# A change to a kernel

A Trainium2 kernel in raw Bass. Each change is traced through the code before it is run; then its result is given, and at the end why.

## The inputs

From the reference program:

~~~python
D_MODEL = 1024
BATCH = 1
SEQ = 256
DEPTH = 1
CONV_CH = 512
CONV_WIDTH = 31
N_HEADS = 8
HEAD_DIM = 64
ATTN_W = N_HEADS * HEAD_DIM
MOBA_BLOCK = 256
MOBA_TOPK = 3
Q_CHUNK = 128
N_EXPERTS = 32
TOP_K = 4
D_FF = D_MODEL
SWIGLU_LIMIT = 7.0
SWIGLU_ALPHA = 1.702
MOE_ROWS = 256
N_IN = 2 * CONV_CH + 3 * ATTN_W + 2 * D_MODEL
EPS = 1e-6
kernel_name = "hybrid_conformer_moba_moe_block"
_drawn_inputs = setup_inputs
def setup_inputs(seed: int = 0) -> dict:
    key = jax.random.key(seed)
    ks = jax.random.split(key, 20)
    L, D, C, A, E, F = DEPTH, D_MODEL, CONV_CH, ATTN_W, N_EXPERTS, D_FF
    n = jax.random.normal
    f32 = jnp.float32
    return {
        "x": n(ks[0], (BATCH, SEQ, D), f32),
        "norm1_g": 1.0 + 0.01 * n(ks[1], (L, D), f32),
        "w_in": n(ks[2], (L, D, N_IN), f32) * D ** -0.5,
        "b_gates": 0.01 * n(ks[3], (L, 2 * D), f32),
        "conv_dw": n(ks[4], (L, CONV_WIDTH, C), f32) * CONV_WIDTH ** -0.5,
        "conv_dw_b": 0.01 * n(ks[5], (L, C), f32),
        "conv_ln_g": 1.0 + 0.01 * n(ks[6], (L, C), f32),
        "conv_ln_b": 0.01 * n(ks[7], (L, C), f32),
        "w_conv_out": n(ks[8], (L, C, D), f32) * C ** -0.5,
        "q_norm_g": 1.0 + 0.01 * n(ks[9], (L, HEAD_DIM), f32),
        "k_norm_g": 1.0 + 0.01 * n(ks[10], (L, HEAD_DIM), f32),
        "w_attn_out": n(ks[11], (L, A, D), f32) * A ** -0.5,
        "w_out": n(ks[12], (L, D, D), f32) * D ** -0.5,
        "norm2_g": 1.0 + 0.01 * n(ks[13], (L, D), f32),
        "w_router": n(ks[14], (L, D, E), f32) * D ** -0.5,
        "b_router": 0.01 * n(ks[15], (L, E), f32),
        "w_up_gate": n(ks[16], (L, E, D, 2 * F), f32) * D ** -0.5,
        "b_up_gate": 0.01 * n(ks[17], (L, E, 2 * F), f32),
        "w_down": n(ks[18], (L, E, F, D), f32) * F ** -0.5,
        "b_down": 0.01 * n(ks[19], (L, E, D), f32),
    }
def setup_inputs(seed=0):
    import zlib
    import numpy as np
    out = dict(_drawn_inputs(seed))
    spreads = {}
    factors = {'norm1_g': 2.987,
     'b_gates': 8.0,
     'conv_dw_b': 8.72,
     'conv_ln_g': 68.217,
     'conv_ln_b': 76.35,
     'q_norm_g': 22.674,
     'k_norm_g': 8.0,
     'b_router': 10.332,
     'b_up_gate': 25.768,
     'b_down': 95.153,
     'norm2_g': 12.052}
    for name, (base, spread) in spreads.items():
        noise = np.random.default_rng([zlib.crc32(name.encode()), seed]).standard_normal(out[name].shape)
        drawn = base * np.exp(spread * noise) if base else spread * noise
        out[name] = __import__('jax').numpy.asarray(drawn.astype(out[name].dtype))
    for name, factor in factors.items():
        out[name] = (out[name] * factor).astype(out[name].dtype)
    return out
~~~

## The kernel

This version passes the check below. Parts that the changes do not touch are left out, as marked.

~~~python
import concourse.bass as bass
from concourse import mybir
from contextlib import ExitStack
F32 = mybir.dt.float32
F32R = mybir.dt.float32r
I32 = mybir.dt.int32
U32 = mybir.dt.uint32
ALU = mybir.AluOpType
ACT = mybir.ActivationFunctionType
AX = mybir.AxisListType
P = 128
T = 256
MT = T // P
D = 1024
KD = D // P
# ... lines 16 to 23 left out
FF = 1024
# ... lines 25 to 31 left out
ITEMS = TOPK * T // SLOTS + E
# ... lines 33 to 36 left out
GROUPS = 9
# ... lines 38 to 43 left out
def hybrid_block(nc, x, norm1_g, w_in, b_gates, conv_dw, conv_dw_b, conv_ln_g, conv_ln_b, w_conv_out,
# ... lines 45 to 47 left out
    with ctx:
# ... lines 49 to 55 left out
        UP_EVEN, EVEN_AT = sb_placed("up_even", KD * 2 * FF)
        UP_ODD, ODD_AT = sb_placed("up_odd", KD * 2 * FF)
        DOWN_EVEN, DOWN_AT = sb_placed("down_even", KD * D)
        DOWN_ODD, ODD_DOWN_AT = sb_placed("down_odd", KD * D)
# ... lines 60 to 62 left out
        E_AT = ODD_DOWN_AT + 4 * 4096
        REG_H = sb("reg_h", [P, 2048])
        REG_M = sb("reg_m", [P, 1280])
        REG_R = sb("reg_r", [P, 1152])
        slots = [REG_E, DOWN_EVEN[:, 0:4096], DOWN_EVEN[:, 4096:8192]]
        def part(name, at, column, n):
            return nc.alloc_sbuf_tensor_at(name, [P, n], F32R, offset=at + 4 * column)
        w_lo = [part("w_lo0", E_AT, 0, 4096), part("w_lo1", DOWN_AT, 0, 4096), part("w_lo2", DOWN_AT, 4096, 4096)]
        w_hi = [part("w_hi0", EVEN_AT, 0, 4096), part("w_hi1", EVEN_AT, 4096, 4096)]
# ... lines 72 to 79 stand in the diff
                for i, n in enumerate(("ao_hi", "ao_lo"))]
        def tmp(at, n, **kw):
            v = UP_ODD[:, at:at + n]
            return v.rearrange("p (a b) -> p a b", **kw) if kw else v
        gates = tmp(0, 4096, a=16)
        xg = tmp(0, 2048, a=KD)
        squares = tmp(0, 1024)
        x_squares = tmp(2048, 1024)
        qn = tmp(2048, 1024, a=MT)
# ... lines 89 to 101 left out
        hx = REG_H[:, :].rearrange("p (m d) -> p m d", m=MT)
        uT = REG_U.rearrange("p (k t) -> p k t", k=KD)
        mixT = uT
        def features(m):
            return hx[:, m, :].rearrange("t (f k) -> t k f", k=KD)
# ... lines 107 to 109 left out
        junk2 = REG_R[:, 0:1024]
# ... lines 111 to 129 left out
        epst = sb("epst", [P, 1])
        st = sb("st", [P, 24])
# ... lines 132 to 152 left out
        before = REG_M[0:E, 562:562 + E]
# ... lines 154 to 170 left out
        bank = [ctx.enter_context(nc.psum_tensor(f"bank{i}", [P, 512], F32)) for i in range(8)]
# ... lines 172 to 181 left out
        def sems(names):
            return [sem(n) for n in names.split()]
# ... lines 184 to 191 left out
        first_row = [sem(f"first_row{k}") for k in range(7)]
# ... lines 193 to 196 left out
        act_step, dve_step, pool_step = sems("act_step dve_step pool_step")
# ... lines 198 to 201 left out
        mix_hi, mix_lo, cv_hi, cv_lo, o_hi = sems("mix_hi mix_lo cv_hi cv_lo o_hi")
# ... lines 203 to 207 left out
        gates_ready, mix_ready, out_quarter, out_eighth = sems("gates_ready mix_ready out_quarter out_eighth")
        wr_ready, std2, rstd2, v0_ready, expg, tab_ready = sems("wr_ready std2 rstd2 v0_ready expg tab_ready")
        parts_full, parts_copied, logits_second, counts_full, counts_read = sems("parts_full parts_copied logits_second counts_full counts_read")
# ... lines 211 to 220 left out
        block = ctx.enter_context(nc.Block())
        win = w_in.rearrange("(p k) n -> p k n", k=KD)
        ATT_W, CONV_W, OUT_W = GROUPS, GROUPS + 1, GROUPS + 2
        watt = w_attn_out.rearrange("(k p) n -> p k n", p=P)
        wconv = w_conv_out.rearrange("(k p) n -> p k n", p=P)
        wout = w_out.rearrange("(k p) n -> p k n", p=P)
        def half_source(i, b):
            ks, ns = slice(4 * b, 4 * b + 4), slice(512 * b, 512 * b + 512)
            if i < GROUPS:
# ... lines 230 to 236 stand in the diff
            return w_hi[1 if i > OUT_W else i % 2]
# ... lines 238 to 244 stand in the diff
                return [t[:, :, 256 * b:256 * b + 256] for t in w_whole(i)]
            return w_half(i, b)
        def arrived(eng, i, b):
            eng.wait_ge(half_in[(i - 1) % 2][b], 16 * ((i + 1) // 2))
        U_XT = 0
        U_G = U_XT + 4
        def group_use(i, b):
            return U_G + 2 * i + b
        U_ATT = U_G + 2 * GROUPS
        U_CONV = U_ATT + 4
        U_OUT = U_CONV + 4
        U_U2T = U_OUT + 4
# ... lines 257 to 266 left out
        def full(eng, u):
            eng.wait_ge(bank_full[u % 4], u // 4 + 1)
        def freed(eng, u):
            eng.wait_ge(bank_free[u % 4], u // 4 + 1)
        def used(eng, i):
            full(eng, LAST_USE[i])
        def half_used(eng, i, b):
            if b == 1 or i < 2:
                used(eng, i)
            elif i < GROUPS:
                eng.wait_ge(first_half_used, i - 1)
# ... lines 278 to 287 stand in the diff
                sp.dma_start(hx[:, m, :], x[m * P:(m + 1) * P, :]).then_inc(x_in[m], 16)
            def up_part(a, c, n):
                return (UP_EVEN, UP_ODD)[a][:, n * c:n * c + n]
            def down_part(a, c, n):
                return (DOWN_EVEN, DOWN_ODD)[a][:, n * c:n * c + n]
            def load_up(a, c, e):
                n = 4 * FF
                sp.dma_start(up_part(a, c, n), w_up_gate[e, :, :].rearrange("(p k) n -> p (k n)", k=KD)[:, n * c:n * c + n]
                             ).then_inc(up_in[a][c // 2], 16)
            def load_up_rows(a, first, end, e):
                n = 2 * FF
                sp.dma_start((UP_EVEN, UP_ODD)[a][:, n * first:n * end],
                             w_up_gate[e, :, :].rearrange("(p k) n -> p (k n)", k=KD)[:, n * first:n * end]
                             ).then_inc(up_in[a][first // UPK], 16)
            def load_down(a, first, end, e):
                n = 2 * D
                sp.dma_start((DOWN_EVEN, DOWN_ODD)[a][:, n * first:n * end],
                             w_down[e, :, :].rearrange("(p r) n -> p (r n)", r=KD)[:, n * first:n * end]
                             ).then_inc(down_in[a][0], 16)
            def load_down_columns(a, first, end, e):
                sp.dma_start((DOWN_EVEN, DOWN_ODD)[a][:, first:end],
                             w_down[e, :, :].rearrange("(p r) n -> p (r n)", r=KD)[:, first:end]
                             ).then_inc(down_in[a][0], 16)
            def load_first_row(k, first=0, end=2 * FF):
                n = 2 * FF
                sp.dma_start(UP_EVEN[:, n * k + first:n * k + end],
                             w_up_gate[0, :, :].rearrange("(p k) n -> p (k n)", k=KD)[:, n * k + first:n * k + end]
                             ).then_inc(first_row[k], 16)
            def load_half(i, b):
                if i >= 3:
                    half_used(sp, i - 2, b)
                sp.dma_start(w_half(i, b)[2], half_source(i, b)).then_inc(half_in[(i - 1) % 2][b], 16)
# ... lines 320 to 330 left out
            first = w_whole(0)[2]
            for c in range(4):
                sp.dma_start(first[:, 2 * c:2 * c + 2, 0:256], win[:, 2 * c:2 * c + 2, 0:256]).then_inc(g0_in[c], 16)
            sp.dma_start(first[:, :, 256:512], win[:, :, 256:512]).then_inc(g0_rest, 16)
# ... lines 335 to 340 left out
            sp.dma_start(up_part(0, 3, 4 * FF), w_up_gate[0, :, :].rearrange("(p k) n -> p (k n)", k=KD)[:, 12 * FF:16 * FF]
                         ).then_inc(first_row[6], 16)
# ... lines 343 to 352 left out
            load_first_row(4)
# ... lines 354 to 357 left out
            for b in range(2):
                load_half(OUT_W, b)
# ... lines 360 to 362 left out
            for b in range(2):
                load_half(OUT_W + 1, b)
                load_first_row(b)
            sp.wait_ge(mix_ready, 4)
            load_up_rows(1, 0, 1, 1)
            sp.wait_ge(mix_lo, 4)
            load_down(1, 0, 1, 1)
            out_used(sp, 0)
            load_down(0, 0, 1, 0)
            out_used(sp, 1)
            load_up_rows(1, 1, 2, 1)
            load_down(0, 1, 2, 0)
# ... lines 375 to 386 stand in the diff
            def items_before(t):
                return sp.value_load(cum[0:1, bass.ds(t + T_FIRST, 1)], min_val=1, max_val=ITEMS - 1)
            def fetch_up(a, e, items):
                n = UPK * 2 * FF
                for c in range(UPS):
                    sp.wait_ge(up_done[c], items)
                    sp.dma_start(up_part(a, c, n), w_up_gate[bass.ds(e, 1), :, :].rearrange("e (p k) n -> p (e k n)", k=KD)[:, n * c:n * c + n]
                                 ).then_inc(up_in[a][c], 16)
            def fetch_third_up(a, items):
                n = 2 * FF
                for first, end, c, done in ((0, 1, 0, up_row[0]), (1, 2, 0, up_row[1]), (2, 4, 0, up_done[0]),
                                            (4, 6, 1, up_done[1]), (6, 8, 1, up_done[1])):
                    sp.wait_ge(done, items)
                    sp.dma_start((UP_EVEN, UP_ODD)[a][:, n * first:n * end],
                                 w_up_gate[2, :, :].rearrange("(p k) n -> p (k n)", k=KD)[:, n * first:n * end]
                                 ).then_inc(up_in[a][c], 16)
            def fetch_down(a, e, items):
                n = DOWNK * D
# ... lines 405 to 408 left out
            def fetch_last_up(a, e, items):
                n = 2 * FF
# ... lines 411 to 416 left out
            def fetch_last_down(a, e, items):
                n = 2 * D
# ... lines 419 to 448 left out
        def _(pool):
            nc.gpsimd.memset(ones[:], 1.0).then_inc(pool_step, 1)
            nc.gpsimd.memset(epst[:], EPS).then_inc(pool_step, 1)
# ... lines 452 to 489 left out
        def _(act):
            steps = [0]
            def step(ins):
                steps[0] += 1
                ins.then_inc(act_step, 1)
                act.wait_ge(act_step, steps[0])
            act.dma_start(g1c[:], norm1_g.rearrange("(p k) -> p k", k=KD)).then_inc(g1_in, 16)
            act.wait_ge(pool_const, 1)
            step(nc.scalar.activation(st[:, 2:3], epst[:], ACT.Sqrt))
            for m in range(MT):
                act.wait_ge(x_in[m], 16)
                step(nc.scalar.activation(x_squares, hx[:, m, :], ACT.Square, accum_out=st[:, m:m + 1]))
            nc.scalar.activation(st[:, 2:4], st[:, 0:2], ACT.Sqrt, bias=epst[:], scale=1.0 / D).then_inc(ssx, 1)
            def weights_high(i, b):
# ... lines 504 to 510 left out
                nc.scalar.activation(hi, w, ACT.Identity).then_inc(w_hi_ready, 1)
            weights_high(0, 1)
            for half in range(2):
                act.wait_ge(u_ready, half + 1)
                ks = slice(4 * half, 4 * half + 4)
                nc.scalar.activation(u_r[0][half], uT[:, ks, :], ACT.Identity).then_inc(u_hi_ready, 1)
            for b in range(2):
                weights_high(1, b)
            full(act, U_G + 1)
            nc.scalar.activation(aT[:, 2:4, :], bank[(U_G + 1) % 4][:].rearrange("p (a b) -> p a b", a=2),
                                 ACT.Identity).then_inc(bank_free[(U_G + 1) % 4], 1)
            for b in range(2):
                weights_high(2, b)
            for b in range(2):
                u = U_G + 2 + b
                full(act, u)
# ... lines 527 to 530 left out
            for i, t in enumerate((qn, kn)):
                for m in range(MT):
                    u = U_G + 4 + 2 * i + m
                    full(act, u)
                    nc.scalar.activation(t[:, m, :], bank[u % 4][:], ACT.Identity).then_inc(q_copied, 1)
                    for h in range(HEADS):
                        c = i * 16 + m * 8 + h
                        o = m * 512 + h * HD
                        ins = nc.scalar.activation(squares[:, o:o + HD], bank[u % 4][:, h * HD:(h + 1) * HD],
                                                   ACT.Square, accum_out=ssqk[:, c:c + 1])
                    ins.then_inc(bank_free[u % 4], 1)
                    freed(act, u)
                    weights_high(4 + i, m)
            nc.scalar.activation(rqk[:], ssqk[:], ACT.Sqrt, bias=epst[:], scale=1.0 / HD).then_inc(qk_std, 1)
            for m in range(MT):
                u = U_G + 8 + m
                full(act, u)
                nc.scalar.activation(vv[:, m, :], bank[u % 4][:], ACT.Identity).then_inc(bank_free[u % 4], 1)
                weights_high(6, m)
            def gate_bank(b, func):
                u = group_use(5, b)
                full(act, u)
                for c in range(2):
                    k = 2 * b + c
                    ins = nc.scalar.activation(gates[:, k, :], bank[u % 4][:, c * T:(c + 1) * T], func, bias=bgc[:, k:k + 1])
                ins.then_inc(bank_free[u % 4], 1)
            for i in range(16):
                if i == 1:
                    act.wait_ge(par_ready, 4)
                    for j in range(4):
                        t, m = divmod(j, 2)
                        act.wait_ge(qkT_full, j + 1)
                        nc.scalar.activation((qT, kT)[t][:, :, m * P:(m + 1) * P], bank[4 + j][:].rearrange("p (a b) -> p a b", a=4),
                                             ACT.Identity, scale=(qg, kg)[t]).then_inc(qkT_ready, 1)
                h = i - EXPS
                if 0 <= h < HEADS:
                    act.wait_ge(nmx_ready, 2 * h + 2)
                    s = sc[h % 3]
                    nc.scalar.activation(s[:, 0:P], s[:, 0:P], ACT.Exp, bias=nmx[:, h % 2, 0:1], scale=-1.0,
                                         accum_out=sm[:, h % 2, 0:1]).then_inc(exp_done, 1)
                    nc.scalar.activation(s[:, P:3 * P], s[:, P:3 * P], ACT.Exp, bias=nmx[:, h % 2, 1:2], scale=-1.0,
                                         accum_out=sm[:, h % 2, 1:2]).then_inc(exp_done, 1)
                h = i - EXPS - 1
                if 0 <= h < HEADS:
                    act.wait_ge(rsm_ready, h + 1)
                    s = sc[h % 3]
                    nc.scalar.activation(s[:, 0:P], s[:, 0:P], ACT.Identity, scale=rsm[:, h % 2, 0:1]).then_inc(p_scaled, 1)
                    nc.scalar.activation(s[:, P:3 * P], s[:, P:3 * P], ACT.Identity, scale=rsm[:, h % 2, 1:2]).then_inc(p_scaled, 1)
                h = i - EXPS - 2
                if 0 <= h < HEADS:
# ... lines 581 to 583 left out
                    nc.scalar.activation(pT[h % 2], T_BANK[:, 0:384].rearrange("p (a b) -> p a b", a=3),
                                         ACT.Identity).then_inc(t_read, 1)
                c, odd = divmod(i - EXPS - 4, 2)
                if 0 <= c < KC and not odd:
                    act.wait_ge(pv_done, 2 * c + 2)
                    nc.scalar.activation(ao_r[0][:, c, :], O_BANK[:, 0:T], ACT.Identity).then_inc(o_hi, 1)
                if i % 4 >= 2 and i < 12:
                    gate_bank(2 * (i // 4) + i % 2, ACT.Identity)
# ... lines 592 to 597 left out
            for b in range(6):
                freed(act, group_use(5, b))
# ... lines 600 to 604 left out
            nc.scalar.activation(st[:, 8:10], VAR_BANK[:, 0:MT], ACT.Sqrt, bias=epst[:], scale=1.0 / CC).then_inc(conv_std, 1)
            for c in range(KC):
                if c % 2 == 0:
                    act.wait_ge(norm_ready, c // 2 + 1)
                nc.scalar.activation(cv[:, c, :], xc[:, c, :], ACT.Silu, bias=lnb[:, c:c + 1], scale=lng[:, c:c + 1]).then_inc(cT_ready, 1)
            for b in range(2):
                act.wait_ge(cT_ready, 2 * b + 2)
                nc.scalar.activation(cv_r[0][:, 2 * b:2 * b + 2, :], cv[:, 2 * b:2 * b + 2, :], ACT.Identity).then_inc(cv_hi, 1)
            weights_high(CONV_W, 1)
            full(act, U_ATT + 3)
            for b in range(2):
                weights_high(OUT_W, b)
            for b in range(4):
# ... lines 618 to 638 stand in the diff
                if m == 0:
                    turned_half(0)
            act.wait_ge(parts_full, 1)
            turned_half(1)
            nc.scalar.activation(mx[:, 0, 0:1], epst[:], ACT.Exp)
            act.wait_ge(v0_ready, 1)
            for m in range(MT):
                nc.scalar.activation(gt4[:, m, :], top[:, m, 0, 0:TOPK], ACT.Exp, bias=st[:, 16 + m:17 + m],
                                     accum_out=st[:, 18 + m:19 + m]).then_inc(expg, 1)
            for m in range(MT):
                nc.scalar.activation(ev[:, m, :], lg[:, m, 0:E], ACT.Exp, bias=st[:, 16 + m:17 + m]).then_inc(expg, 1)
            act.wait_ge(gt_full, 1)
            nc.scalar.activation(gT[:], GT, ACT.Identity).then_inc(gt_copied, 1)
# ... lines 652 to 655 left out
            with act.Fori(0, items) as n:
                act.wait_ge(clip_ready, n + 1)
                nc.scalar.activation(ACT_B, ACT_A, ACT.Sigmoid, scale=ALPHA).then_inc(sigm_ready, 1)
                act.wait_ge(hotT_ready, n + 2)
                act.wait_ge(scattered, n + 1)
                for half, done in enumerate((down_left, down_done[DOWNS - 1])):
                    act.wait_ge(done, n + 1)
                    r = slice(half * 64, half * 64 + 64)
                    nc.scalar.activation(ys[0:64, half, :], YB[r, :], ACT.Identity, scale=gslot[r, :]).then_inc(y_high, 1)
            for half, done in enumerate((scattered_left, scattered)):
                act.wait_ge(done, items + 1)
                nc.scalar.activation(outs[:, 0, 512 * half:512 * half + 512], acc[half][:], ACT.Identity).then_inc(out_first, 1)
# ... lines 668 to 670 left out
        def _(dve):
# ... lines 672 to 676 left out
            def step(ins):
                dve.wait_ge(dve_step, done(ins))
            nc.vector.memset(hotT[:].bitcast(F32), 0.0).then_inc(hotT_ready, 1)
            dve.wait_ge(g1_in, 16)
            for b in range(4):
                u = U_XT + b
                full(dve, u)
# ... lines 684 to 686 left out
                if b == 0:
                    dve.wait_ge(ssx, 1)
                    nc.vector.reciprocal(st[:, 4:6], st[:, 2:4]).then_inc(rstd_ready, 1)
            for b in range(4):
                freed(dve, U_XT + b)
            dve.wait_ge(rstd_row, 1)
            for half in range(2):
                ks = slice(4 * half, 4 * half + 4)
                nc.vector.tensor_tensor(uT[:, ks, :], xg[:, ks, :], RSTD_BANK[:, 0:T].unsqueeze(1).to_broadcast([P, 4, T]),
                                        ALU.mult).then_inc(u_ready, 1)
            step(nc.vector.tensor_copy(rstd_c, RSTD_BANK[:, 0:T]))
# ... lines 698 to 702 left out
            for half in range(2):
                dve.wait_ge(u_ready, half + 1)
                dve.wait_ge(u_hi_ready, half + 1)
                ks = slice(4 * half, 4 * half + 4)
                nc.vector.tensor_tensor(u_r[1][half], uT[:, ks, :], u_r[0][half].bitcast(F32), ALU.subtract).then_inc(u_lo_ready, 1)
            full(dve, U_G)
# ... lines 709 to 721 left out
            def taps(first, end, channels=range(KC)):
                for w in range(first, end):
# ... lines 724 to 735 left out
            for b in range(2):
                for u in (U_G + b, U_G + 2 + b):
                    freed(dve, u)
# ... lines 739 to 761 left out
            for i, t in enumerate((qn, kn)):
# ... lines 763 to 774 left out
            for h in range(HEADS + 1):
                if h < HEADS:
# ... lines 777 to 781 left out
                    for j, part in enumerate((slice(0, P), slice(P, 3 * P))):
                        nc.vector.tensor_tensor_reduce(s[:, part], dist[:, part], S_BANKS[h % 2][:, part], slope, LARGEST,
# ... lines 784 to 799 left out
            def channel_sums(out, t):
                step(nc.vector.tensor_tensor(out[:, 0:2, :], t[:, 0:2, :], t[:, 2:4, :], ALU.add))
# ... lines 802 to 809 left out
            step(nc.vector.scalar_tensor_tensor(xc, MEAN_BANK[:, 0:T].unsqueeze(1).to_broadcast([P, KC, T]), -1.0 / CC, cv,
                                                ALU.mult, ALU.add))
            step(nc.vector.tensor_tensor(sq, xc, xc, ALU.mult))
# ... lines 813 to 817 left out
            nc.vector.reciprocal(st[:, 10:12], st[:, 8:10]).then_inc(conv_rstd, 1)
# ... lines 819 to 823 left out
            def att_mix(b):
                u = U_ATT + b
                full(dve, u)
                nc.vector.tensor_tensor(mixT[:, 2 * b:2 * b + 2, :], bank[u % 4][:].rearrange("p (a b) -> p a b", a=2),
                                        gates[:, 8 + 2 * b:10 + 2 * b, :], ALU.mult).then_inc(bank_free[u % 4], 1)
            freed(dve, LAST_USE[GROUPS - 1])
# ... lines 830 to 837 left out
            weights_low(OUT_W, 0)
            def mix_add(b):
                u = U_CONV + b
                full(dve, u)
                if b >= 1:
                    dve.wait_ge(mix_ready, b)
                nc.vector.tensor_tensor(prod, bank[u % 4][:].rearrange("p (a b) -> p a b", a=2),
                                        gates[:, 2 * b:2 * b + 2, :], ALU.mult).then_inc(bank_free[u % 4], 1)
                freed(dve, u)
                freed(dve, U_ATT + b)
# ... lines 848 to 855 stand in the diff
            mix_low(0)
            mix_add(2)
            mix_low(1)
            weights_low(OUT_W, 1)
            mix_add(3)
            mix_low(2)
            mix_low(3)
            for b in range(2):
                weights_low(OUT_W + 1, b)
            def add_to_h(n, m):
                u = U_OUT + 2 * n + m
                full(dve, u)
                hs = hx[:, m, n * 512:(n + 1) * 512]
                nc.vector.tensor_tensor(hs, hs, bank[u % 4][:], ALU.add).then_inc(bank_free[u % 4], 1)
            def build_hot(slot, e):
                for m in range(MT):
                    nc.vector.tensor_scalar(hot[:, m, :], slot, pos[:, m, e], st[:, 6 + m:7 + m], ALU.is_equal, ALU.mult).then_inc(hot_built, 1)
            def build_rest(slot, e):
                for m in range(MT):
                    nc.vector.tensor_scalar(hotg[:, m, :].rearrange("p (r s) -> p r s", r=REP),
                                            slot.unsqueeze(1).to_broadcast([P, REP, SLOTS]),
                                            pos[:, m, e], None, ALU.is_equal).then_inc(rest_built, 1)
                    nc.vector.tensor_scalar(gcur[:, m:m + 1], gate[:, m, e], 1.0, None, ALU.mult).then_inc(rest_built, 1)
            def build_sel(e):
                nc.vector.tensor_scalar(sel[:], quarter_of[:], pick[:, e], None, ALU.mult).then_inc(sel_ready, 1)
            done(nc.vector.memset(lg[:, :, E:E + 4], -LARGEST))
# ... lines 882 to 900 stand in the diff
            dve.wait_ge(small_in, 32)
            def biased(m, logits):
                return nc.vector.scalar_tensor_tensor(lg[:, m, 0:E], logits, st[:, 6 + m:7 + m], brt[:], ALU.mult, ALU.add)
            def largest(m):
                step(nc.vector.max(top[:, m, 0, :], lg[:, m, 0:E]))
                step(nc.vector.match_replace(kept[:, m, :], top[:, m, :, 0:4], lg[:, m, :], LARGEST))
            def choose(m):
                nc.vector.tensor_tensor(msk[:, m, :], kept[:, m, 0:E], lg[:, m, 0:E], ALU.not_equal).then_inc(tab_ready, 1)
            full(dve, U_LOG)
            biased(0, bank[U_LOG % 4][:, 0:E]).then_inc(bank_free[U_LOG % 4], 1)
            freed(dve, U_LOG)
            largest(0)
            copy_parts(1)
            choose(0)
            dve.wait_ge(logits_second, 1)
            step(biased(1, bank[U_LOG % 4][:, E:2 * E]))
            largest(1)
            choose(1)
            nc.vector.tensor_scalar(st[:, 16:18], top[:, :, 0, 0], -1.0, None, ALU.mult).then_inc(v0_ready, 1)
            full(dve, U_TAB)
# ... lines 921 to 924 left out
            freed(dve, U_TAB)
            build_hot(iota[:, 1:1 + SLOTS], slice(0, 1))
# ... lines 927 to 932 left out
            step(nc.vector.tensor_reduce(exp_col[:, 0:1], steps_over[:], AX.X, ALU.add))
            nc.vector.tensor_copy(cum[0:1, T_LEAD:T_LEAD + 1], exp_col[0:1, 0:1]).then_inc(lead_ready, 1)
            dve.wait_ge(expg, 2 * MT)
            step(nc.vector.reciprocal(st[:, 18:20], st[:, 18:20]))
            for m in range(MT):
                nc.vector.scalar_tensor_tensor(gate[:, m, :], ev[:, m, :], st[:, 18 + m:19 + m], msk[:, m, :], ALU.mult, ALU.mult).then_inc(gate_ready, 1)
# ... lines 939 to 946 left out
            full(dve, U_WIDE)
            w = bank[U_WIDE % 4][0:E, 0:1]
            step(nc.vector.scalar_tensor_tensor(key[:, 0:1], exp_col[:, 1:2], -2.0, w, ALU.add, ALU.subtract))
            step(nc.vector.tensor_scalar(key[:, 1:2], w, float(WIDE_EVERY), WIDE_FIRST + 0.5, ALU.mult, ALU.add))
            dve.wait_ge(wide_ready, 1)
            step(nc.vector.tensor_scalar(key[:, 2:3], key[:, 1:2], key[:, 0:1], wide[:], ALU.subtract, ALU.mult))
            nc.vector.tensor_tensor(key[:, 3:4], key[:, 2:3], key[:, 0:1], ALU.add).then_inc(bank_free[U_WIDE % 4], 1)
            freed(dve, U_WIDE)
            full(dve, U_KEYS)
            step(nc.vector.tensor_scalar(before[:], bank[U_KEYS % 4][0:E, 0:E], key[:, 3:4], None, ALU.is_lt))
            step(nc.vector.tensor_reduce(turn[:], before[:], AX.X, ALU.add))
            nc.vector.tensor_scalar(at_turn[:], iota[0:E, 0:E + 1], turn[:], None, ALU.is_equal).then_inc(bank_free[U_KEYS % 4], 1)
            full(dve, U_TURN)
            nc.vector.tensor_copy(by_turn[:], bank[U_TURN % 4][0:E, 0:2]).then_inc(turn_copied, 1)
            nc.vector.tensor_copy(cum[0:1, T_ORDER:T_ORDER + E], bank[U_TURN % 4][0:1, 64:64 + E]).then_inc(order_ready, 1)
            full(dve, U_ENDS)
            nc.vector.tensor_scalar(past, iota[0:E, 0:ITEMS], bank[U_ENDS % 4][0:E, 0:1], None, ALU.is_ge).then_inc(bank_free[U_ENDS % 4], 1)
            full(dve, U_ITEMS)
# ... lines 965 to 967 left out
            step(nc.vector.tensor_tensor(trow, iota[0:1, 0:ITEMS], ib[0:1, 128:128 + ITEMS], ALU.subtract))
# ... lines 969 to 978 left out
            with dve.Fori(0, items) as n:
# ... lines 980 to 1001 left out
                for half in range(2):
                    r = slice(half * 64, half * 64 + 64)
# ... lines 1004 to 1006 left out
            for half, done in enumerate((scattered_left, scattered)):
# ... lines 1008 to 1010 left out
        def _(pe):
            mm = nc.tensor.matmul
            def claim(u):
                if u >= 4:
                    freed(pe, u - 4)
# ... lines 1016 to 1031 left out
            def rstd_broadcast():
                pe.wait_ge(rstd_ready, 1)
                for m in range(MT):
                    ins = mm(RSTD_BANK[:, m * P:(m + 1) * P], st[:, 4 + m:5 + m].to_broadcast([P, P]), ident[:], start=True, stop=True)
                ins.then_inc(rstd_row, 1)
            def product3(o, lhs, rhs, n, ks=None, before=None):
                for k in ks or range(n):
                    if before and k % 2 == 0:
                        before(k)
                    for i, (a, b) in enumerate(((0, 0), (0, 1), (1, 0))):
                        ins = mm(o, lhs(a, k), rhs(b, k), start=(k == 0 and i == 0), stop=(k == n - 1 and i == 2))
                return ins
            def split(i, b):
                pe.wait_ge(w_lo_ready, 2 * i + b)
            def product3_by_part(o, lhs, rhs, n, low):
                for a, b in ((0, 0), (1, 0), (0, 1)):
                    if a == 1:
                        split(0, 1)
# ... lines 1050 to 1064 left out
            def channel_group_bank(i, b, before=None):
                split(i, b)
# ... lines 1067 to 1069 left out
                for c in range(2):
                    ch = 2 * b + c
                    ins = product3(bank[u % 4][:, c * T:(c + 1) * T], lambda a, k: w[a][:, k, ch * P:(ch + 1) * P],
                                   feature, KD, before=before if c == 0 else None)
                ins.then_inc(bank_full[u % 4], 1)
            claim(U_G)
            for c in range(2):
                for k in range(KD):
                    if c == 0 and k % 2 == 0:
                        freed(pe, U_XT + k // 2)
# ... lines 1080 to 1086 left out
            channel_group_bank(1, 0, lambda k: split(1, k // 4))
# ... lines 1088 to 1093 left out
            def half_products(o, lhs, rhs, b, clear, ks=range(KD // 2)):
                for k in ks:
                    for i, (x, y) in enumerate(((0, 0), (0, 1), (1, 0))):
                        ins = mm(o, lhs(x, k), rhs(y, k), start=(clear and k == 0 and i == 0),
                                 stop=(b == 1 and k == KD // 2 - 1 and i == 2), skip_group_check=True)
                return ins
            def token_group(i, base):
                for b in range(2):
                    split(i, b)
                    w = w_half(i, b)
                    for m in range(MT):
# ... lines 1105 to 1107 left out
                        ins = half_products(bank[u % 4][:], lambda a, k: u_r[a][b][:, k, m * P:(m + 1) * P],
# ... lines 1109 to 1113 left out
            def channel_group(i, after):
                for b in range(2):
                    split(i, b)
                    w = w_half(i, b)
                    for c in range(KC):
                        u = group_use(i, c // 2)
                        if b == 0 and c % 2 == 0:
                            claim(u)
                        ins = half_products(bank[u % 4][:, c % 2 * T:(c % 2 + 1) * T], lambda a, k: w[a][:, k, c * P:(c + 1) * P],
                                            lambda a, k: u_r[a][b][:, k, :], b, b == 0 and c % 2 == 0)
                        if b == 1 and c % 2 == 1:
                            ins.then_inc(bank_full[u % 4], 1)
                        elif b == 0 and c == KC - 1:
# ... lines 1127 to 1144 stand in the diff
                token_group(i, U_G + 2 * i)
            def head(h):
                q0 = (h % 2) * HD
                return slice(q0, q0 + HD), h // 2
            def scores(c):
                pair = [head(h) for h in (2 * c, 2 * c + 1)]
                if c == 0:
                    pe.wait_ge(qkT_ready, 4)
                else:
                    pe.wait_ge(nmx_ready, 4 * c)
                for i, (r, _) in enumerate(pair):
                    mm(S_BANKS[i][:, 0:P], qT[r, c, 0:P], kT[r, c, 0:P], start=True, stop=True)
                for i, (r, _) in enumerate(pair):
# ... lines 1158 to 1165 left out
            def attend(c):
# ... lines 1167 to 1171 left out
                for i, r in enumerate(pair):
                    mm(O_BANK[r, 0:P], v[i][0], pT[i][:, 0, :], start=True, stop=True)
                for i, r in enumerate(pair):
                    mm(O_BANK[r, P:T], v[i][0], pT[i][:, 1, :], start=True, stop=False)
                for i, r in enumerate(pair):
# ... lines 1177 to 1184 left out
            def between(i):
# ... lines 1186 to 1193 left out
                if 0 <= c < KC and not odd:
                    if c == 0:
                        freed(pe, U_G + 8)
                        freed(pe, U_G + 9)
# ... lines 1198 to 1200 left out
            def branch(i, base, src, b, before=None, after=None):
                if b % 2 == 0:
                    split(i, b // 2)
                w = w_half(i, b // 2)
                u = base + b
                claim(u)
                for c in range(2):
                    ch = 2 * (b % 2) + c
                    ins = product3(bank[u % 4][:, c * T:(c + 1) * T], lambda a, k: w[a][:, k, ch * P:(ch + 1) * P],
                                   lambda a, k: src[a][:, k, :], KC, before=before if c == 0 else None)
# ... lines 1211 to 1223 left out
            def conv_scale():
                pe.wait_ge(conv_rstd, 1)
                for m in range(MT):
                    ins = mm(VAR_BANK[:, T + m * P:T + (m + 1) * P], st[:, 10 + m:11 + m].to_broadcast([P, P]), ident[:], start=True, stop=True)
                ins.then_inc(rstd_full, 1)
            conv_mean()
            pe.wait_ge(o_read, KC)
            branch(ATT_W, U_ATT, ao_r, 0)
            branch(ATT_W, U_ATT, ao_r, 1, after=conv_variance)
            branch(ATT_W, U_ATT, ao_r, 2, after=conv_scale)
# ... lines 1234 to 1249 stand in the diff
                for b in range(2):
                    u = U_U2T + 2 * m + b
                    claim(u)
                    for j in range(4):
                        k = 4 * b + j
                        ins = nc.tensor.transpose(bank[u % 4][:, j * P:(j + 1) * P], features(m)[:, k, :], ident[:])
                    ins.then_inc(bank_full[u % 4], 1)
            def logit_parts(m, b):
                freed(pe, U_U2T + 2 * m + b)
                for q in range(4):
                    k = 4 * b + q
                    ins = mm(PARTS[m][q * E:(q + 1) * E, 0:P], wr[:, k, :], u2T[:, k, :],
                             start=(b == 0), stop=(b == 1), skip_group_check=True)
                return ins
# ... lines 1264 to 1275 stand in the diff
            transpose_h(1)
            pe.wait_ge(pool_const, 14)
            pe.wait_ge(parts_copied, 1)
            claim(U_LOG)
            mm(bank[U_LOG % 4][:, 0:E], parts[:, 0, :], pick[:], start=True, stop=True).then_inc(bank_full[U_LOG % 4], 1)
            clear(0)
            logit_parts(1, 0)
            logit_parts(1, 1).then_inc(parts_full, 1)
            clear(1)
# ... lines 1285 to 1287 left out
            def gather(o):
                for m in range(MT):
                    for q in range(REP):
                        ins = mm(o[q * SLOTS:(q + 1) * SLOTS, 0:256], hot[:, m, :], hx[:, m, 256 * q:256 * q + 256],
# ... lines 1292 to 1298 left out
            def bias(n):
                pe.wait_ge(sel_ready, n + 1)
                mm(UP[:], sel[:], bup[:], start=True, stop=False, skip_group_check=True)
            freed(pe, U_U2T + 2)
            pe.wait_ge(bup_in, 64)
            bias(0)
# ... lines 1305 to 1309 left out
            freed(pe, U_LOG)
# ... lines 1311 to 1316 left out
            def rank_experts():
                freed(pe, U_WIDE)
                claim(U_KEYS)
                mm(bank[U_KEYS % 4][0:E, 0:E], key[:, 3:4].to_broadcast([E, E]), ident[0:E, 0:E], start=True, stop=True).then_inc(bank_full[U_KEYS % 4], 1)
            def order_experts():
                freed(pe, U_KEYS)
# ... lines 1323 to 1337 left out
            def list_tiles():
# ... lines 1339 to 1341 left out
                freed(pe, U_ENDS)
# ... lines 1343 to 1349 left out
            def scatter(n):
                for half, done in enumerate((scattered_left, scattered)):
                    pe.wait_ge(y_ready, 2 * n + 1 + half)
                    for m in range(MT):
                        ins = mm(acc[2 * m + half][:], hotT[:, m, :], ys[:, half, :], start=False, stop=False, skip_group_check=True)
                    ins.then_inc(done, 1)
            def up_landed(a, c, pair):
                return 16 * pair + ((32, 16), (64, 48))[a][c]
            def tile(n, a, pair, first=False, last=False):
                if last:
                    pe.wait_ge(clip_ready, n)
                    pe.wait_ge(lin_ready, n)
                    bias(n)
                pe.wait_ge(xt_ready, n + 1)
                for k in range(KD):
# ... lines 1365 to 1371 stand in the diff
                        ins = mm(UP[q * SLOTS:(q + 1) * SLOTS, :], XT[:, k, :], up_columns(a, k, q),
                                 start=False, stop=(k == KD - 1), skip_group_check=True)
                    if k % UPK == UPK - 1:
                        ins.then_inc(up_done[k // UPK], 1)
                    elif first and k < 2:
                        ins.then_inc(up_row[k], 1)
                    if first and k in table_steps:
                        table_steps[k]()
                pe.wait_ge(hotT_ready, n + 1)
# ... lines 1381 to 1387 left out
                if first:
                    pe.wait_ge(gt_copied, 1)
                gather(ROWS)
                def next_bias():
                    pe.wait_ge(clip_ready, n + 1)
                    pe.wait_ge(lin_ready, n + 1)
                    bias(n + 1)
# ... lines 1395 to 1400 left out
                for r, half in order:
# ... lines 1402 to 1404 left out
                    ins = mm(YB[row:row + SLOTS, :], actT[:, r, :], down[a][:, r, half * 512:(half + 1) * 512],
                             start=(r < 2), stop=(r >= KD - 2), skip_group_check=True)
# ... lines 1407 to 1409 left out
            def tiles_of(e, a, pair, last=False):
                first = pe.value_load(cum[0:1, bass.ds(e, 1)], min_val=0, max_val=ITEMS - 1)
                end = pe.value_load(cum[0:1, bass.ds(e + 1, 1)], min_val=1, max_val=ITEMS - 1)
                with pe.Fori(first, end) as n:
                    tile(n, a, pair, last=last)
            end = pe.alloc_register("first_end")
            with pe.Fori(0, end) as n:
                tile(n, 0, 0, first=True)
                pe.wait_ge(cum_ready, 1)
                pe.reg_load(end, cum[0:1, 1:2])
            tiles_of(1, 1, 0)
            for j in range(4):
                mm(acc[j][:], ident[:], hx[:, j // 2, j % 2 * 512:(j % 2 + 1) * 512], start=False, stop=False, skip_group_check=True)
            pe.wait_ge(bdown_in, 32)
            for m in range(MT):
                for half in range(2):
                    r = slice(half * E, half * E + E)
                    mm(acc[2 * m + half][:], gT[r, m * P:(m + 1) * P], bdown[r, :], start=False, stop=False, skip_group_check=True)
# ... lines 1428 to 1438 left out
def kernel(**inputs):
# ... lines 1440 to 1449 left out
    result = nc.dram_tensor("out_0", (T, D), F32, kind="ExternalOutput").ap()
    hybrid_block(nc, *args, result)
    r = run_bass_kernel_spmd(nc, [arrays], core_ids=[0])
    return r.results[0]["out_0"].reshape(1, T, D)
~~~

## The check

Each version is built for the chip and then run in the instruction-level simulator with its race detector on. The run must end, and the outputs must be finite and agree with the reference within bounds. A version can fail by a data race, a semaphore race, a deadlock, NaN or inf, wrong values, a read of memory that it has not written, or a refusal by the build. The simulator fills memory that was never written with NaN and refuses most reads of bytes that still belong to an earlier tile.

## Change 1, to the kernel above

~~~diff
--- before.py
+++ after.py
@@ -72,8 +72,9 @@
         u_r = [[part(f"{n}{j}", EVEN_AT, 8192 + 2048 * j + 1024 * i, 1024)[:, :].rearrange("p (k t) -> p k t", k=KD // 2)
                 for j in range(2)] for i, n in enumerate(("u_hi", "u_lo"))]
         cv_r = [u_r[i][1] for i in range(2)]
-        m_r = [[part(n, ODD_AT, 2048 + 1024 * i, 1024)[:, :].rearrange("p (k t) -> p k t", k=KD // 2), u_r[i][1]]
-               for i, n in enumerate(("mix_hi0", "mix_lo0"))]
+        m_r = [[part(f"{n}{j}", at, column + 512 * i, 512)[:, :].rearrange("p (k t) -> p k t", k=2)
+                for j, (at, column) in enumerate(((ODD_AT, 2048), (ODD_AT, 3072), (EVEN_AT, 10240), (EVEN_AT, 11264)))]
+               for i, n in enumerate(("mix_hi", "mix_lo"))]
         def feature(i, k):
             return u_r[i][k // 4][:, k % 4, :]
         ao_r = [part(n, ODD_AT, 4096 + 1024 * i, 1024)[:, :].rearrange("p (k t) -> p k t", k=KC)
@@ -230,7 +231,8 @@
                 return win[:, ks, 512 * i:512 * i + 512]
             if i < OUT_W:
                 return (watt, wconv)[i - ATT_W][:, :, ns]
-            return wout[:, 4 * (i - OUT_W):4 * (i - OUT_W) + 4, ns]
+            k = 4 * (i - OUT_W) + 2 * b
+            return wout[:, k:k + 2, :]
         def place(i):
             return 1 + (i - 1) % 2 if i else 0
         def high(i):
@@ -238,7 +240,7 @@
         def w_whole(i):
             return [t.rearrange("p (k n) -> p k n", k=KD) for t in (high(i)[:, :], w_lo[place(i)][:, :], slots[place(i)])]
         def w_half(i, b):
-            return [t[:, 2048 * b:2048 * b + 2048].rearrange("p (k n) -> p k n", k=4)
+            return [t[:, 2048 * b:2048 * b + 2048].rearrange("p (k n) -> p k n", k=4 if i < OUT_W else 2)
                     for t in (high(i), w_lo[place(i)], slots[place(i)])]
         def w_split(i, b):
             if i == 0:
@@ -278,10 +280,10 @@
             else:
                 full(eng, (U_ATT, U_CONV)[i - ATT_W] + 1)
         def out_used(eng, quarter):
-            if quarter < 2:
+            if quarter < 3:
                 eng.wait_ge(out_quarter, quarter + 1)
             else:
-                full(eng, U_OUT + (1, 3)[quarter - 2])
+                full(eng, U_OUT + 3)
         @block.sync
         def _(sp):
             for m in range(MT):
@@ -375,12 +377,13 @@
             out_used(sp, 2)
             load_first_row(2)
             load_down(0, 2, 3, 0)
+            load_first_row(5, 0, FF)
             sp.wait_ge(out_eighth, 1)
             load_first_row(3, 0, FF)
             load_down_columns(0, 6 * D, 7 * D, 0)
             out_used(sp, 3)
             load_first_row(3, FF, 2 * FF)
-            load_first_row(5)
+            load_first_row(5, FF, 2 * FF)
             load_down_columns(0, 7 * D, 8 * D, 0)
             def expert_of(t):
                 return sp.value_load(cum[0:1, bass.ds(t + T_ORDER, 1)], min_val=0, max_val=E - 1)
@@ -618,21 +621,20 @@
                 act.wait_ge(mix_ready, b + 1)
                 if b == 2:
                     full(act, U_CONV + 3)
-                nc.scalar.activation(m_r[0][b // 2][:, 2 * (b % 2):2 * (b % 2) + 2, :], mixT[:, 2 * b:2 * b + 2, :], ACT.Identity).then_inc(mix_hi, 1)
+                nc.scalar.activation(m_r[0][b], mixT[:, 2 * b:2 * b + 2, :], ACT.Identity).then_inc(mix_hi, 1)
             for b in range(2):
                 out_used(act, b)
                 weights_high(OUT_W + 1, b)
             step(nc.scalar.activation(st[:, 14:15], epst[:], ACT.Sqrt))
-            for m in range(MT):
-                freed(act, U_OUT + m)
-                step(nc.scalar.activation(junk2[:, 0:512], hx[:, m, 0:512], ACT.Square, accum_out=st[:, 22 + m:23 + m]))
-            step(nc.scalar.activation(st[:, 20:22], st[:, 22:24], ACT.Identity, bias=epst[:], scale=1.0 / D))
             def turned_half(m):
                 u = U_U2T + 2 * m + 1
                 full(act, u)
                 nc.scalar.activation(u2T[:, 4:8, :], bank[u % 4][:].rearrange("p (a b) -> p a b", a=4),
                                      ACT.Identity).then_inc(bank_free[u % 4], 1)
             for m in range(MT):
+                freed(act, U_OUT + m)
+                step(nc.scalar.activation(junk2[:, 512:1024], hx[:, m, 0:512], ACT.Square, accum_out=st[:, 22 + m:23 + m]))
+                step(nc.scalar.activation(st[:, 20 + m:21 + m], st[:, 22 + m:23 + m], ACT.Identity, bias=epst[:], scale=1.0 / D))
                 freed(act, U_OUT + 2 + m)
                 step(nc.scalar.activation(junk2[:, 512:1024], hx[:, m, 512:1024], ACT.Square, accum_out=st[:, 12 + m:13 + m]))
                 nc.scalar.activation(st[:, 14 + m:15 + m], st[:, 12 + m:13 + m], ACT.Sqrt, bias=st[:, 20 + m:21 + m], scale=1.0 / D).then_inc(std2, 1)
@@ -848,8 +850,7 @@
                 nc.vector.tensor_tensor(mixT[:, 2 * b:2 * b + 2, :], mixT[:, 2 * b:2 * b + 2, :], prod, ALU.add).then_inc(mix_ready, 1)
             def mix_low(b):
                 dve.wait_ge(mix_hi, b + 1)
-                m = slice(2 * (b % 2), 2 * (b % 2) + 2)
-                nc.vector.tensor_tensor(m_r[1][b // 2][:, m, :], mixT[:, 2 * b:2 * b + 2, :], m_r[0][b // 2][:, m, :].bitcast(F32),
+                nc.vector.tensor_tensor(m_r[1][b], mixT[:, 2 * b:2 * b + 2, :], m_r[0][b].bitcast(F32),
                                         ALU.subtract).then_inc(mix_lo, 1)
             mix_add(0)
             mix_add(1)
@@ -882,19 +883,21 @@
             done(nc.vector.memset(top[:, :, 1, 0:4], -LARGEST))
             dve.wait_ge(pool_const, 14)
             build_sel(slice(0, 1))
-            for m in range(MT):
-                add_to_h(0, m)
             def copy_parts(m):
                 dve.wait_ge(parts_full, m + 1)
                 nc.vector.tensor_copy(parts[:, m, :], PARTS[m][:, 0:P]).then_inc(parts_copied, 1)
-            for m in range(MT):
-                add_to_h(1, m)
-                if m == 1:
-                    dve.wait_ge(std2, 1)
-                    copy_parts(0)
+            def turned_half(m):
                 u = U_U2T + 2 * m
                 full(dve, u)
                 nc.vector.tensor_copy(u2T[:, 0:4, :], bank[u % 4][:].rearrange("p (a b) -> p a b", a=4)).then_inc(bank_free[u % 4], 1)
+            add_to_h(0, 0)
+            add_to_h(1, 0)
+            add_to_h(0, 1)
+            turned_half(0)
+            add_to_h(1, 1)
+            dve.wait_ge(std2, 1)
+            copy_parts(0)
+            turned_half(1)
             dve.wait_ge(std2, MT)
             nc.vector.reciprocal(st[:, 6:8], st[:, 14:16]).then_inc(rstd2, 1)
             dve.wait_ge(rstd2, 1)
@@ -1127,18 +1130,16 @@
                             ins.then_inc(first_half_used, 1)
                         if c % 2 == 1:
                             after(2 * b + c // 2)
-            def out_product(n, m, first, end, before=None):
-                b = first // (KD // 2)
-                w = w_half(OUT_W + b, n)
+            def out_product(j, n, m, ks=range(2)):
+                w = w_half(OUT_W + j // 2, j % 2)
                 u = U_OUT + 2 * n + m
-                if first == 0:
+                if j == 0:
                     claim(u)
-                for k in range(first - 4 * b, end - 4 * b):
-                    if before:
-                        before(4 * b + k)
-                    ins = half_products(bank[u % 4][:], lambda a, k: m_r[a][b][:, k, m * P:(m + 1) * P],
-                                        lambda a, k: w[a][:, k, :], b, b == 0, (k,))
-                if end == KD:
+                for k in ks:
+                    for i, (x, y) in enumerate(((0, 0), (0, 1), (1, 0))):
+                        ins = mm(bank[u % 4][:], m_r[x][j][:, k, m * P:(m + 1) * P], w[y][:, k, 512 * n:512 * n + 512],
+                                 start=(j == 0 and k == 0 and i == 0), stop=(j == 3 and k == 1 and i == 2), skip_group_check=True)
+                if j == 3 and ks[-1] == 1:
                     ins.then_inc(bank_full[u % 4], 1)
                 return ins
             for i in range(2, 5):
@@ -1234,16 +1235,13 @@
             branch(ATT_W, U_ATT, ao_r, 3)
             for b in range(4):
                 branch(CONV_W, U_CONV, cv_r, b, (lambda k: pe.wait_ge(cv_lo, k // 2 + 1)) if b == 0 else None)
-            def mix_landed(k):
-                pe.wait_ge(mix_lo, k // 2 + 1)
-            for n in range(2):
-                split(OUT_W, n)
-                for m in range(MT):
-                    ins = out_product(n, m, 0, 4, mix_landed if (n, m) == (0, 0) else None)
+            for j in range(3):
+                split(OUT_W + j // 2, j % 2)
+                pe.wait_ge(mix_lo, j + 1)
+                for n in range(2):
+                    for m in range(MT):
+                        ins = out_product(j, n, m)
                 ins.then_inc(out_quarter, 1)
-            split(OUT_W + 1, 0)
-            for m in range(MT):
-                out_product(0, m, 4, 8, mix_landed if m == 0 else None)
             def transpose_h(m):
                 freed(pe, U_OUT + m)
                 freed(pe, U_OUT + 2 + m)
@@ -1264,12 +1262,16 @@
             def clear(j):
                 mm(acc[j][:, 0:T], hotT[:, 0, :], hotT[:].rearrange("p m t -> p (m t)"), start=True, stop=False, skip_group_check=True)
             split(OUT_W + 1, 1)
-            out_product(1, 0, 4, 6)
-            out_product(1, 1, 4, 6).then_inc(out_eighth, 1)
-            out_product(1, 0, 6, 8)
-            out_product(1, 1, 6, 7)
+            pe.wait_ge(mix_lo, 4)
+            for n in range(2):
+                for m in range(MT):
+                    ins = out_product(3, n, m, (0,))
+            ins.then_inc(out_eighth, 1)
+            out_product(3, 0, 0, (1,))
+            out_product(3, 1, 0, (1,))
+            out_product(3, 0, 1, (1,))
             transpose_h(0)
-            out_product(1, 1, 7, 8)
+            out_product(3, 1, 1, (1,))
             pe.wait_ge(wr_ready, 1)
             logit_parts(0, 0)
             logit_parts(0, 1).then_inc(parts_full, 1)
@@ -1365,7 +1367,7 @@
                     if last and k >= UPK:
                         pe.wait_ge(last_up[k - UPK], 16)
                     elif first and k < 7:
-                        pe.wait_ge(first_row[k], 32 if k == 3 else 16)
+                        pe.wait_ge(first_row[k], 32 if k in (3, 5) else 16)
                     elif not first and k % UPK == 0:
                         pe.wait_ge(up_in[a][k // UPK], up_landed(a, k // UPK, pair))
                     for q in range(REP):
~~~

### Trace

1. The diff in order.
 - `m_r`: four quarter pairs of 512+512 columns, at UP_ODD 2048 and 3072 and UP_EVEN 10240 and 11264.
 - `half_source`, `w_half`: halves of `w_out` hold two k rows of 1024 columns (i = 11, 12).
 - `out_used`: quarter 2 waits `out_quarter` 3; quarter 3 waits `full(U_OUT + 3)`.
 - sync queue: row 5 is loaded in two halves on `first_row[5]`.
 - ACT: mix high parts by quarter; squares run per m, all into `junk2[:, 512:1024]`.
 - DVE: `mix_low` by quarter; `add_to_h` reordered; `turned_half` added.
 - PE: `out_product(j, n, m, ks)` over four quarters; new out_quarter, out_eighth and bank_full places.
 - PE `tile`: `first_row[5]` is waited to 32.

2. Shapes and the contraction. `half_source(11, b)` gives k = 2b, `half_source(12, b)` gives k = 4 + 2b; `wout[:, k:k + 2, :]` is [128, 2, 1024]. The destination `w_half(i, b)[2]` is 2048 columns with k=2, so n = 1024: equal. For i = 9, 10, `4 if i < OUT_W` keeps the old view. `out_product(j, ...)` takes `w_half(OUT_W + j // 2, j % 2)`: j = 0 has rows 0, 1; j = 1 rows 2, 3; j = 2 rows 4, 5; j = 3 rows 6, 7. `m_r[.][b]` is copied from `mixT[:, 2 * b:2 * b + 2, :]`, the same rows. The stationary operand is [128, 128], the moving one [128, 512], both F32R, the output one 512-column bank. Each half of the columns, `512 * n`, goes to bank n. The product is the same sum.

3. Bytes of `m_r`. hi/lo: j = 0 at ODD 2048..2560 / 2560..3072; j = 1 at 3072..3584 / 3584..4096; j = 2 at EVEN 10240..10752 / 10752..11264; j = 3 at 11264..11776 / 11776..12288. No overlap among them, and the same total span as before.

4. Does the new high quarter 1 overwrite gates still to be read? `gates = tmp(0, 4096, a=16)`, so columns 3072..3584 are gates 12 and 13, read by `att_mix(2)`. ACT waits `mix_ready` 2, whose increment is the add of `mix_add(1)`. Of the attention uses `mix_add(1)` itself waits by name only `freed(dve, U_ATT + 1)`, not use 24. Can `att_mix(2)` be unfinished? Every `mix_add` call and everything after it is printed, and none of it calls `att_mix`, so the `att_mix` calls stand in the omitted lines before `weights_low(OUT_W, 0)`. The Trainium skill's tensor engine page gives the VectorE queue as strict FIFO, and its VectorE page says a next op not held can start early, but `mix_add(1)` also sits behind its own `mix_add(0)`, several complete waits (`freed(dve, u)`, `dve.wait_ge(mix_ready, b)`) and `weights_low`. The read of `att_mix(2)` is several waited VectorE instructions back when `mix_ready` reaches 2. The kernel relies on one increment of the last of a run elsewhere, as in `gate_bank`, where two ACTIVATEs share one `bank_free`. Gates 8..9, under quarter 0, are covered by `freed(dve, U_ATT + 0)`. The `mix_low` writes are DVE's own, later still, behind `dve.wait_ge(mix_hi, b + 1)`, which ACT raises only after `mix_ready` b + 1. Closed, with a small remainder as the calls are not printed.

5. Quarters 2 and 3 lie over `cv_r` (EVEN 10240..12288), read by the CONV products. ACT at b = 2 waits `full(act, U_CONV + 3)`, use 29, the last reader. b = 3 follows on the same queue, and `mix_low(2)` waits `mix_hi` 3. Closed.

6. PE order. U_OUT = 30, so uses 30..33 are banks 2, 3, 0, 1. In j = 0 each (n, m) claims once, in use order 30, 31, 32, 33; claim 33 waits use 29, freed by `mix_add(3)`. Does `mix_add(3)` depend on `out_quarter`? Before it on DVE stand `mix_low(1)` (needs `mix_hi` 2) and `weights_low(OUT_W, 1)` (ACT's `weights_high(OUT_W, b)` precedes the mix loop). ACT's mix loop needs only `mix_ready` and use 29. So there is no cycle. Only then does ACT meet `out_used(act, 0)` and write `weights_high(12, 0)`.
 `start` is true once per bank, at j = 0, k = 0, i = 0; the four banks are separate, so no `first_mm` clears another group. j = 1: split(11, 1) and `mix_lo` 2. j = 2: split(12, 0), `mix_lo` 3. j = 3: split(12, 1), `mix_lo` 4.

7. Overwrites released by the counts. Both 11 and 12 use `w_hi[1]` (EVEN 4096..8192). `weights_high(12, b)` overwrites half b after `out_quarter` b + 1, and half b of 11 is read by j = b alone: closed.
 SP: `out_used(sp, 0)` frees DOWN_EVEN 0..2048 (low half 0 of 11): loaded by `load_down(0, 0, 1, 0)`. `out_used(sp, 1)` frees ODD 2048..4096 (`m_r` quarters 0, 1) and DOWN_EVEN 2048..4096. `out_quarter` 3 frees EVEN 4096..6144, DOWN_EVEN 4096..6144 and EVEN 10240..11264, exactly `load_first_row(2)`, `load_down(0, 2, 3, 0)` and `load_first_row(5, 0, FF)`. `out_eighth` follows all four k = 0 products of j = 3: EVEN 6144..7168 and DOWN_EVEN 6144..7168 are free. The rest waits use 33, whose last product is `out_product(3, 1, 1, (1,))`; quarter 3's bytes 11264..12288 go then. The skill's tensor engine page says MATMULs complete in program order, so one increment on the last covers the others. Closed.

8. `first_row[5]`: two increments of 16, and the wait is `32 if k in (3, 5)`. The skill's DMA page warns of partial counts when two DMAs share a semaphore, but 32 is the full total of both. Closed.

9. Increments. In j = 3 with ks (0,), `ks[-1] == 1` is false, so no `bank_full`; out_eighth gets one. With (1,), each bank gets one, in the order 30, 32, 31, 33; the semaphores are per bank, so the values stay u // 4 + 1.

10. Deadlock around `transpose_h(0)`. It waits freed 30 and 32, claims 34 (freed 30) and 35 (freed 31). DVE does add(0,0), add(1,0), add(0,1), which need full 30, 32, 31, all issued before the transposes. Then DVE's `turned_half(0)` waits full 34. PE goes on to `out_product(3, 1, 1, (1,))`, then logits: freed 34 is DVE's copy, freed 35 ACT's. ACT reaches `turned_half(0)` after freed 30 and 32. `add_to_h(1, 1)` waits 33. No cycle. `transpose_h(1)` claims 36 and 37, freed by 32 and 33; add(1,1) precedes the `copy_parts(0)` wait, and `parts_full` 1 is issued before `transpose_h(1)`. Closed.

11. `u2T` reuse: DVE's `turned_half(1)` follows `copy_parts(0)`, which waits `parts_full` 1, after both logit products of m = 0. ACT keeps `act.wait_ge(parts_full, 1)`. Closed.

12. The squares. ACT m = 1 now squares the first half after `std2` 1, when DVE may write `parts`. Where `parts` lies is left out. The new target is `junk2[:, 512:1024]`, which the kernel before the change already wrote for m = 1 after `std2` 1, so no later write enters columns 0:512. Successive writes to that region are waited by `step`. `st[:, 20 + m:21 + m]` is waited by `step` before it is the bias of Sqrt. The sum is (s1 + s2)/D + EPS as before.

13. Forecast. Nothing fails on the printed lines. The riskiest new access is ACT's write of mix high quarter 1 over gates 12 and 13; it closes with `act.wait_ge(mix_ready, b + 1)` behind DVE's earlier `att_mix` and the waits in `mix_add`. The next is row 5's early load, closed by `out_quarter` 3. The forecast is that the version passes.

Verdict before the run: it passes the check (chance of passing: 87 in 100).

### Result

The version passed the check. It also gave the right result on a Trainium2 chip.

## Why change 1 passed

A near version failed with a data race:

~~~text
RaceCondition: Single-core race (core 0)
WRITE(reg_r) without proper synchronization with prior op WRITE(reg_r) which is Activation instruction #157, but this WRITE is only synchronized with Activation instructions through #156.
Prior Instruction I-790 : ACT Activation wait:S[bank_free3]>=8 out=[dt.float32@reg_r_set:[[1152, 128], [1, 512]], dt.float32@st_set+23:[[24, 128], [1, 1]]] in=[dt.float32@reg_h_set+1024:[[2048, 128], [1, 512]], 0, 1, 0] func=ActivationFunctionType.Square  update:S[act_step]++1
Current Instruction I-1344 : DVE TensorCopy wait:S[parts_full]>=1 out=[dt.float32@reg_r_set:[[1152, 128], [1, 128]]] in=[dt.float32@bank6_set:[[512, 128], [1, 128]]]  update:S[parts_copied]++1
~~~

From that version to this one:

~~~diff
--- before.py
+++ after.py
@@ -634,5 +634,5 @@
             for m in range(MT):
                 freed(act, U_OUT + m)
-                step(nc.scalar.activation(junk2[:, 0:512], hx[:, m, 0:512], ACT.Square, accum_out=st[:, 22 + m:23 + m]))
+                step(nc.scalar.activation(junk2[:, 512:1024], hx[:, m, 0:512], ACT.Square, accum_out=st[:, 22 + m:23 + m]))
                 step(nc.scalar.activation(st[:, 20 + m:21 + m], st[:, 22 + m:23 + m], ACT.Identity, bias=epst[:], scale=1.0 / D))
                 freed(act, U_OUT + 2 + m)
~~~

The easiest place to break is the scratch output of ACT's squares. They now run per `m`, so the first-half square for `m = 1` follows the `std2` increment of `m = 0`. DVE's `copy_parts(0)` waits for `std2` 1 and `parts_full` 1; neither covers that later square.

The near version wrote it to `junk2[:, 0:512]`. The message names the pair: I-790, the Square with `st_set+23` waiting `bank_free3` >= 8 (use 31, so `m = 1`), and I-1344, the copy of `parts` into `reg_r` columns 0 to 127. The copy is ordered only through Activation #156, likely ACT's `turned_half(0)`, whose `bank_free` the logit products wait for; the Square is #157.

This version writes `junk2[:, 512:1024]`, so ACT's late square and the copy touch different bytes. Before the change both first-half squares preceded the first `std2` increment, and `dve.wait_ge(std2, 1)` ordered them before the copy.

The rule comes from the message: two engines' writes to the same bytes need a wait that covers the earlier one. What the near version's race would do on a chip is not run.

The trace in hindsight. Step 12 decided it: it found the `m = 1` square running after `std2` 1 and closed it with the new target, since "no later write enters columns 0:512". It had to leave the place of `parts` open; the message puts the first copy in columns 0 to 127, which confirms the closure. No conclusion is false, but two sentences are. Step 2 says that column half n "goes to bank n": out_product writes `bank[u % 4]` with u = U_OUT + 2 * n + m, so n = 0 goes to banks 2 and 3 and n = 1 to banks 0 and 1, as step 6 has it. Step 4 says that everything after the `mix_add` calls is printed: several later DVE lines are left out, but each `mix_add(b)` waits `freed(dve, U_ATT + b)`, so `att_mix(b)` must still come earlier on the DVE queue.

Step 4 rested on left-out lines, the `att_mix` calls before `weights_low(OUT_W, 0)`. The run reported no race on gates 12 and 13, and the chip result was right; the ordering itself stays unprinted.

To carry over. When a change moves an instruction past the semaphore increment that another engine waits on, check its discarded outputs too: scratch sharing bytes with that engine's buffer needs a covering wait or separate columns.
